# A change to a kernel

A Trainium2 kernel in Tile. Each change is traced through the code before it is run; then its result is given, and at the end why.

## The reference

~~~python
import numpy as np
def setup_inputs():
    batch, seq, dim = 32, 512, 1024
    return {
        "x": np.random.randn(batch, seq, dim).astype(np.float32),
        "eps": 1e-5,
    }
def reference(x: np.ndarray, eps: float) -> np.ndarray:
    mean = np.mean(x, axis=-1, keepdims=True)
    var = np.var(x, axis=-1, keepdims=True)
    return ((x - mean) / np.sqrt(var + eps)).astype(np.float32)
import numpy as _np_drawn
_drawn = setup_inputs
def setup_inputs():
    _np_drawn.random.seed(194170406)
    return _drawn()
~~~

## The kernel

This version passes the check below.

~~~python
from contextlib import ExitStack
import concourse.bass as bass
import concourse.tile as tile
from concourse import bass_utils, mybir
from concourse._compat import with_exitstack
@with_exitstack
def kernel_body(
    ctx: ExitStack,
    tc: tile.TileContext,
    x: bass.AP,
    eps: bass.AP,
    out: bass.AP,
):
    nc = tc.nc
    P = nc.NUM_PARTITIONS
    eps_val = float(eps) if not isinstance(eps, bass.AP) else 1e-5
    x2 = x.flatten_outer_dims()
    o2 = out.flatten_outer_dims()
    N, D = x2.shape
    BN_MAX = nc.vector.BN_STATS_FMAX
    assert D % BN_MAX == 0
    NSUB = D // BN_MAX
    K = 4
    rows_per_tile = P * K
    assert N % rows_per_tile == 0
    ntiles = N // rows_per_tile
    xin = ctx.enter_context(tc.tile_pool(name="xin", bufs=6))
    yout = ctx.enter_context(tc.tile_pool(name="yout", bufs=6))
    st = ctx.enter_context(tc.tile_pool(name="st", bufs=4))
    fdt = mybir.dt.float32
    AF = mybir.ActivationFunctionType
    ALU = mybir.AluOpType
    for t in range(ntiles):
        rows = slice(t * rows_per_tile, (t + 1) * rows_per_tile)
        xt = xin.tile([P, K, D], fdt)
        nc.sync.dma_start(out=xt, in_=x2[rows].rearrange("(p k) d -> p k d", p=P))
        stats = st.tile([P, K, NSUB, 6], fdt)
        mv = st.tile([P, K, 2], fdt)
        for k in range(K):
            for s in range(NSUB):
                nc.vector.bn_stats(
                    out=stats[:, k, s, :],
                    in_=xt[:, k, s * BN_MAX : (s + 1) * BN_MAX],
                )
            nc.vector.bn_aggr(out=mv[:, k, :], in_=stats[:, k, :, :])
        negmean = st.tile([P, K], fdt)
        nc.vector.tensor_scalar_mul(out=negmean, in0=mv[:, :, 0], scalar1=-1.0)
        vpe = st.tile([P, K], fdt)
        nc.vector.tensor_scalar(
            out=vpe, in0=mv[:, :, 1], scalar1=eps_val, scalar2=None, op0=ALU.add
        )
        ivar = st.tile([P, K], fdt)
        nc.vector.reciprocal(out=ivar, in_=vpe)
        rstd = st.tile([P, K], fdt)
        nc.scalar.activation(out=rstd, in_=ivar, func=AF.Sqrt, bias=0.0, scale=1.0)
        nmr = st.tile([P, K], fdt)
        nc.gpsimd.tensor_mul(out=nmr, in0=negmean, in1=rstd)
        yt = yout.tile([P, K, D], fdt)
        for k in range(K):
            nc.scalar.activation(
                out=yt[:, k, :],
                in_=xt[:, k, :],
                func=AF.Identity,
                bias=nmr[:, k : k + 1],
                scale=rstd[:, k : k + 1],
            )
        dst = o2[rows].rearrange("(p k) d -> p k d", p=P)
        nc.scalar.dma_start(out=dst, in_=yt)
_INS = ['x', 'eps']
_OUTS = [((32, 512, 1024), 'float32')]
_NUMBERS = {'eps': 1e-05}
def kernel(**inputs):
    import numpy as _np
    import concourse.bacc as _bacc
    import concourse.tile as _tile
    from concourse import mybir as _mybir
    from concourse.bass_utils import run_bass_kernel_spmd as _run
    nc = _bacc.Bacc("TRN2", target_bir_lowering=False, num_devices=1)
    arrays, args = {}, []
    for name in _INS:
        if name in _NUMBERS:
            args.append(_NUMBERS[name])
            continue
        a = _np.ascontiguousarray(inputs[name])
        if a.dtype.kind in "iu":
            a = a.astype(_np.int64)
        arrays[f"in_{name}_dram"] = a
        args.append(nc.dram_tensor(f"in_{name}_dram", a.shape, _mybir.dt.from_np(a.dtype), kind="ExternalInput").ap())
    for i, (shape, dtype) in enumerate(_OUTS):
        dt = _mybir.dt.from_np(_np.dtype(dtype))
        args.append(nc.dram_tensor(f"out_{i}_dram", shape, dt, kind="ExternalOutput").ap())
    with _tile.TileContext(nc) as tc:
        kernel_body(tc, *args)
    r = _run(nc, [arrays], core_ids=[0])
    got = tuple(r.results[0][f"out_{i}_dram"] for i in range(len(_OUTS)))
    return got[0]
~~~

## The check

Each version is built for the chip and then run in the instruction-level simulator with its race detector on. The run must end, and the outputs must be finite and agree with the reference within bounds. A version can fail by a data race, a semaphore race, a deadlock, NaN or inf, wrong values, a read of memory that it has not written, or a refusal by the build. The simulator fills memory that was never written with NaN and refuses most reads of bytes that still belong to an earlier tile. Tile gives a tile its slot at its first write; tiles of one tag take their slots in the order in which the code first writes them, while other ready work may be reordered; a deadlock over slots is found when the kernel is built.

## Change 1, to the kernel above

~~~diff
--- before.py
+++ after.py
@@ -3,6 +3,8 @@
 import concourse.tile as tile
 from concourse import bass_utils, mybir
 from concourse._compat import with_exitstack
+TILES = (4, 6, 10, 10, 10, 10, 10, 10, 10, 10, 10, 10, 10, 6, 2)
+SLOT, SLOTS = 10, 5
 @with_exitstack
 def kernel_body(
     ctx: ExitStack,
@@ -18,54 +20,149 @@
     o2 = out.flatten_outer_dims()
     N, D = x2.shape
     BN_MAX = nc.vector.BN_STATS_FMAX
-    assert D % BN_MAX == 0
     NSUB = D // BN_MAX
-    K = 4
-    rows_per_tile = P * K
-    assert N % rows_per_tile == 0
-    ntiles = N // rows_per_tile
-    xin = ctx.enter_context(tc.tile_pool(name="xin", bufs=6))
-    yout = ctx.enter_context(tc.tile_pool(name="yout", bufs=6))
-    st = ctx.enter_context(tc.tile_pool(name="st", bufs=4))
+    H = 2 * NSUB
+    assert sum(TILES) * P == N
     fdt = mybir.dt.float32
     AF = mybir.ActivationFunctionType
     ALU = mybir.AluOpType
-    for t in range(ntiles):
-        rows = slice(t * rows_per_tile, (t + 1) * rows_per_tile)
-        xt = xin.tile([P, K, D], fdt)
-        nc.sync.dma_start(out=xt, in_=x2[rows].rearrange("(p k) d -> p k d", p=P))
-        stats = st.tile([P, K, NSUB, 6], fdt)
-        mv = st.tile([P, K, 2], fdt)
+    def sbuf(name, shape):
+        return ctx.enter_context(nc.sbuf_tensor(name, shape, fdt))
+    plan, row, pos = [], 0, 0
+    for K in TILES:
+        at = pos % (SLOT * SLOTS)
+        plan.append((K, row, at, at // SLOT))
+        row += K
+        pos += K
+    ctx.enter_context(tc.tile_critical(no_gpsimd_drain=True))
+    ring = sbuf("ring", [P, SLOT * SLOTS, D])
+    stats = sbuf("stats", [P, SLOT * SLOTS, NSUB, 6])
+    half = sbuf("half", [P, SLOT, 2])
+    dev = sbuf("dev", [P, SLOT, H])
+    ss, nmean, std, rstd, nmr = (
+        sbuf(n, [P, 2, SLOT]) for n in ("ss", "nmean", "std", "rstd", "nmr")
+    )
+    eps_t = sbuf("eps_t", [P, 1])
+    sem = nc.alloc_semaphore
+    places = sorted({(at, K) for K, row, at, slot in plan})
+    landed = {p: sem(f"landed_{p[0]}_{p[1]}") for p in places}
+    stored = {p: sem(f"stored_{p[0]}_{p[1]}") for p in places}
+    taken, pool, act = sem("taken"), sem("pool"), sem("act")
+    def rows_of(a, row, K):
+        return a[row * P : (row + K) * P].rearrange("(p k) d -> p k d", p=P)
+    owner, wait = {}, []
+    count = {p: 0 for p in places}
+    for t, (K, row, at, slot) in enumerate(plan):
+        gone = sorted({owner[r] for r in range(at, at + K) if r in owner})
+        for g in gone:
+            p = plan[g][2], plan[g][0]
+            if g == gone[-1]:
+                break
+            nc.sync.wait_ge(stored[p], 16 * sum(1 for q in plan[: g + 1] if (q[2], q[0]) == p))
+        dma = nc.sync.dma_start(out=ring[:, at : at + K, :], in_=rows_of(x2, row, K))
+        if gone:
+            p = plan[gone[-1]][2], plan[gone[-1]][0]
+            n = sum(1 for q in plan[: gone[-1] + 1] if (q[2], q[0]) == p)
+            dma._wait_ge(stored[p], 16 * n)
+        dma.then_inc(landed[at, K], 16)
+        owner.update((r, t) for r in range(at, at + K))
+    def statistics(K, at):
         for k in range(K):
             for s in range(NSUB):
-                nc.vector.bn_stats(
-                    out=stats[:, k, s, :],
-                    in_=xt[:, k, s * BN_MAX : (s + 1) * BN_MAX],
+                i = nc.vector.bn_stats(
+                    out=stats[:, at + k, s, :],
+                    in_=ring[:, at + k, s * BN_MAX : (s + 1) * BN_MAX],
                 )
-            nc.vector.bn_aggr(out=mv[:, k, :], in_=stats[:, k, :, :])
-        negmean = st.tile([P, K], fdt)
-        nc.vector.tensor_scalar_mul(out=negmean, in0=mv[:, :, 0], scalar1=-1.0)
-        vpe = st.tile([P, K], fdt)
-        nc.vector.tensor_scalar(
-            out=vpe, in0=mv[:, :, 1], scalar1=eps_val, scalar2=None, op0=ALU.add
+                if k == 0 and s == 0:
+                    i._wait_ge(landed[at, K], 16)
+                if k == 0 and s == 1:
+                    i.then_inc(landed[at, K], -16)
+                if k == K - 1 and s == NSUB - 1:
+                    i.then_inc(taken, 1)
+    for K, row, at, slot in plan:
+        statistics(K, at)
+    npool, after_std, ready = 0, [], []
+    def gp(i, own=None, other=None):
+        nonlocal npool
+        if other is not None:
+            i._wait_ge(*other)
+        elif own:
+            i._wait_ge(pool, own)
+        i.then_inc(pool, 1)
+        npool += 1
+        return npool
+    g = nc.gpsimd
+    gp(g.memset(eps_t[:], eps_val))
+    for t, (K, row, at, slot) in enumerate(plan):
+        b = t % 2
+        parts = stats[:, at : at + K].rearrange("p g s (h c) -> p g (s h) c", h=2)
+        mean4, m2 = parts[:, :, :, 1], parts[:, :, :, 2]
+        nm, d, h = nmean[:, b, :K], dev[:, :K], half[:, :K]
+        n = gp(
+            g.tensor_tensor(out=h, in0=mean4[:, :, 0:2], in1=mean4[:, :, 2:4], op=ALU.add),
+            other=(taken, t + 1),
         )
-        ivar = st.tile([P, K], fdt)
-        nc.vector.reciprocal(out=ivar, in_=vpe)
-        rstd = st.tile([P, K], fdt)
-        nc.scalar.activation(out=rstd, in_=ivar, func=AF.Sqrt, bias=0.0, scale=1.0)
-        nmr = st.tile([P, K], fdt)
-        nc.gpsimd.tensor_mul(out=nmr, in0=negmean, in1=rstd)
-        yt = yout.tile([P, K, D], fdt)
+        n = gp(g.tensor_tensor(out=nm, in0=h[:, :, 0], in1=h[:, :, 1], op=ALU.add), n)
+        n = gp(
+            g.tensor_scalar(out=nm, in0=nm, scalar1=-1.0 / H, scalar2=None, op0=ALU.mult), n
+        )
+        n = gp(
+            g.tensor_tensor(
+                out=d, in0=mean4, in1=nm.unsqueeze(2).to_broadcast([P, K, H]), op=ALU.add
+            ),
+            n,
+        )
+        n = gp(g.tensor_mul(out=d, in0=d, in1=d), n)
+        n = gp(
+            g.tensor_scalar(
+                out=d, in0=d, scalar1=float(D // H), scalar2=None, op0=ALU.mult
+            ),
+            n,
+        )
+        n = gp(g.tensor_tensor(out=d, in0=d, in1=m2, op=ALU.add), n)
+        n = gp(g.tensor_tensor(out=h, in0=d[:, :, 0:2], in1=d[:, :, 2:4], op=ALU.add), n)
+        n = gp(
+            g.tensor_tensor(out=ss[:, b, :K], in0=h[:, :, 0], in1=h[:, :, 1], op=ALU.add), n
+        )
+        after_std.append(n)
+        n = gp(
+            g.tensor_scalar(
+                out=rstd[:, b, :K],
+                in0=std[:, b, :K],
+                scalar1=-1.0,
+                scalar2=None,
+                op0=ALU.pow,
+            ),
+            other=(act, row + t + 1),
+        )
+        ready.append(
+            gp(g.tensor_mul(out=nmr[:, b, :K], in0=nm, in1=rstd[:, b, :K]), n)
+        )
+    for t, (K, row, at, slot) in enumerate(plan):
+        b = t % 2
+        nc.scalar.activation(
+            out=std[:, b, :K],
+            in_=ss[:, b, :K],
+            func=AF.Sqrt,
+            bias=eps_t[:],
+            scale=1.0 / D,
+        )._wait_ge(pool, after_std[t]).then_inc(act, 1)
         for k in range(K):
-            nc.scalar.activation(
-                out=yt[:, k, :],
-                in_=xt[:, k, :],
+            i = nc.scalar.activation(
+                out=ring[:, at + k, :],
+                in_=ring[:, at + k, :],
                 func=AF.Identity,
-                bias=nmr[:, k : k + 1],
-                scale=rstd[:, k : k + 1],
-            )
-        dst = o2[rows].rearrange("(p k) d -> p k d", p=P)
-        nc.scalar.dma_start(out=dst, in_=yt)
+                bias=nmr[:, b, k : k + 1],
+                scale=rstd[:, b, k : k + 1],
+            ).then_inc(act, 1)
+            if k == 0:
+                i._wait_ge(pool, ready[t])
+        nc.scalar.dma_start(
+            out=rows_of(o2, row, K), in_=ring[:, at : at + K, :]
+        )._wait_ge(act, row + K + t + 1).then_inc(stored[at, K], 16)
+    for p in places:
+        n = sum(1 for q in plan if (q[2], q[0]) == p)
+        nc.sync.wait_ge(stored[p], 16 * n)
 _INS = ['x', 'eps']
 _OUTS = [((32, 512, 1024), 'float32')]
 _NUMBERS = {'eps': 1e-05}
~~~

### Trace

1. Hunks in order. (a) Module constants `TILES`, `SLOT, SLOTS = 10, 5`. (b) Pools, `K`, `ntiles` and the `D % BN_MAX` assert go; `H = 2 * NSUB`, a plan and a critical section arrive, with raw SBUF tensors `ring`, `stats`, `half`, `dev`, five [P,2,10] tensors and `eps_t`. (c) Semaphores: `landed`/`stored` per place, plus `taken`, `pool`, `act`. (d) SP loads into `ring`. (e) VectorE keeps only `bn_stats`. (f) GpSimd does the aggregation, reciprocal and `nmr`. (g) ScalarE does Sqrt, in-place Identity and the stores. (h) SP waits at the end. No PSUM is touched.

2. Coverage: 4+6+11×10+6+2 = 128 and 128×128 = 16384 = N, so the assert holds. Positions: t0 at 0 (K=4), t1 at 4 (K=6), t2..t5 at 10, 20, 30, 40, t6 at 0, t7..t10 at 10..40, t11 at 0, t12 at 10, t13 at 20 (K=6), t14 at 26 (K=2). Every tile ends at or below row 50. `rows_of` uses the same p,k mapping for load and store, so the output row matches its input row.

3. Space, per partition, with NSUB = 2 (the 0:2 and 2:4 slices need H = 4): `ring` 50×1024×4 = 204800; `stats` 50×2×6×4 = 2400; `half` 80; `dev` 160; five at 80 = 400; `eps_t` 4. Sum 207844 B. The Trainium skill's SBUF page gives 224 KiB less 16 KiB scratch, about 208 KiB. About 5000 B remain; rounding the small tensors to 32 B adds 124 B. It fits.

4. Semaphore count: the places are (0,4), (4,6), (0,10), (10,10), (20,10), (30,10), (40,10), (20,6), (26,2), nine in all. 18 + 3 = 21 semaphores.

5. Does a load overwrite unread or unstored rows? t0..t5 have empty `gone`. t6 has gone [0,1]: `nc.sync.wait_ge(stored[p], ...)` waits on (0,4) at 16, then the DMA itself waits on (4,6) at 16. t7 waits (10,10) at 16. t11 has gone [6] and waits (0,10) at 16. t12 has gone [7]; the sum over `plan[:8]` counts t2 and t7, giving 32. t13 and t14 both have gone [8] and wait (20,10) at 32. Each store reads `ring` after ScalarE finished, and its full 16 means the data has landed. Could two stores on one `stored` mix their partial counts? t7's store follows t7's load, which waited for t2's full 16; at most one is in flight per place.

6. `landed` is reused with a subtraction: `i.then_inc(landed[at, K], -16)`. Place (10,10): t2's load brings 16, the first `bn_stats` waits for 16, the second takes it to 0. t7's load can add only after `stored` of t2, which follows ScalarE, GpSimd, and `taken` from t2's last `bn_stats`. VectorE is strict FIFO, so the subtraction precedes that. The increments and the subtraction are ordered. For K=2, the subtraction (k=0, s=1) and `taken` (k=1, s=1) are on different instructions. Whether the builder encodes a negative amount on a compute instruction is not shown; the skill gives +1 as the compute amount. That leaves a small H risk, with no printed line refusing it.

7. VectorE neighbours: consecutive `bn_stats` write disjoint six-element groups and read only `ring`, so no same-engine hazard arises. Rewriting `stats` rows at t6 comes after t6's load, which followed stores t0 and t1, hence GpSimd's reads of those rows.

8. GpSimd values: `pool` reaches 1 after `memset`, then 11 per tile. Tile 0: the nine-instruction aggregation ends at 10 (`after_std[0]`), pow is 11, `nmr` is 12 (`ready[0]`). Tile 1: 21 and 23. Tile 14 ends at 166. Each consumer waits for its predecessor through `i._wait_ge(pool, own)`, which meets the GpSimd warning about different cores. The exceptions use `other`. The first add waits `taken` and writes `half`; the previous reader of `half`, the `ss` add, was complete before Sqrt, and the previous pow waited on Sqrt. The add may overlap the previous `nmr` multiply, but shares no bytes with it. Pow waits `act`, and Sqrt had waited for `ss`. Its output feeds `nmr` with wait n.

9. ScalarE values: `act` is row + t before tile t; Sqrt makes it row+t+1, exactly pow's wait. Tile 0: Sqrt 1, Identities to 5, store waits 0+4+0+1 = 5. Tile 1: Sqrt 6, store 12. Tile 14: row 126, pow waits 141, store waits 143, the total 128+15. Identity k=0 waits `ready[t]`; later ones follow in FIFO order. `eps_t` was written at `pool` 1, before `after_std[0]` = 10.

10. Two-deep buffers: could pool write `ss[b]` of t+2 before Sqrt t reads? Pow of t+1 waited for Sqrt t+1, later on ScalarE. `rstd[b]` and `nmr[b]` of t+2 are written after `act` ≥ row(t+2)+t+3, which includes every Identity of t and t+1. `std[b]` of t+2 is written after `after_std[t+2]`, later than pow t. `nmean[b]` was last read by `nmr` of t, and the t+2 chain waits past that count.

11. Does anything stall in a circle? Loads wait only on older stores; Sqrt t waits on GpSimd t, which waits on VectorE t; pow t waits on Sqrt t, whose own wait is an earlier GpSimd count. Stores wait on ScalarE work already queued ahead. No cycle is formed.

12. Arithmetic: `parts` merges s (step 6) and h (step 3) into four groups of step 3. nm = −mean of four equal-size means; ss = Σm2 + 256·Σdev², with D//H = 256. Sqrt(ss/1024 + eps), pow −1, and −mean·rstd as bias agree with the reference, given fields (count, mean, M2) per half. The skill does not say that layout. In-place Identity names identical elements, and VectorE had finished reading by `taken`. No GpSimd operand is in PSUM. Whether pow is accepted there is unstated.

13. Weighing: no race, cycle or unwritten read was found. The riskiest new access is t7's reuse of rows 10..19; `dma._wait_ge(stored[p], 16 * n)` closes it. The remaining doubt is builder acceptance of −16 and pow, and the statistics layout. A pass is forecast.

Verdict before the run: it passes the check (chance of passing: 77 in 100).

### Result

The version was refused by the build.

~~~text
AssertionError: tensor_scalar on nc.gpsimd: op0=pow and op1=bypass must each be one of bypass, add, subtract, mult, max, min, is_equal, is_gt, is_ge, is_le, is_lt, the Pool engine's TENSOR_SCALAR op set (neuron-cc: NCC_IXCG966 "Instruction engine check failed (Pool)"; a bit-vector op pair is a Vector-engine-only form there, NCC_IBIR766). not_equal and the bit-vector ops run on nc.vector.tensor_scalar; divide, pow, mod and abs_max on neither engine's tensor_scalar
  line 190, in kernel: kernel_body(tc, *args)
  line 129, in kernel_body: g.tensor_scalar(
~~~

## Trying a fix

Steps 12 and 13 left the acceptance of pow open; the message settles it. Line 129 in kernel_body is the `g.tensor_scalar(` with `op0=ALU.pow` that turns `std` into `rstd`; its single operation gives op1=bypass. Pool's printed TENSOR_SCALAR set holds add and mult but not pow, and the message says that pow runs on neither engine's tensor_scalar, so moving that call to VectorE cannot help. The other `g.tensor_scalar` calls use mult, which the set holds. The repair must supply 1/std before `nmr`. `nc.vector.reciprocal` is taken because the passing kernel already builds it. VectorE must wait for the Sqrt of tile t and then signal GpSimd. If every `bn_stats` stood before the first reciprocal, load 6 would wait for a store that never came, so the reciprocals must be interleaved.

~~~diff
--- before.py
+++ after.py
@@ -48,5 +48,5 @@
     landed = {p: sem(f"landed_{p[0]}_{p[1]}") for p in places}
     stored = {p: sem(f"stored_{p[0]}_{p[1]}") for p in places}
-    taken, pool, act = sem("taken"), sem("pool"), sem("act")
+    taken, pool, act, inv = sem("taken"), sem("pool"), sem("act"), sem("inv")
     def rows_of(a, row, K):
         return a[row * P : (row + K) * P].rearrange("(p k) d -> p k d", p=P)
@@ -80,6 +80,15 @@
                 if k == K - 1 and s == NSUB - 1:
                     i.then_inc(taken, 1)
-    for K, row, at, slot in plan:
+    def invert(t):
+        K, row, at, slot = plan[t]
+        b = t % 2
+        nc.vector.reciprocal(
+            out=rstd[:, b, :K], in_=std[:, b, :K]
+        )._wait_ge(act, row + t + 1).then_inc(inv, 1)
+    for t, (K, row, at, slot) in enumerate(plan):
         statistics(K, at)
+        if t > 0:
+            invert(t - 1)
+    invert(len(plan) - 1)
     npool, after_std, ready = 0, [], []
     def gp(i, own=None, other=None):
@@ -126,16 +135,9 @@
         )
         after_std.append(n)
-        n = gp(
-            g.tensor_scalar(
-                out=rstd[:, b, :K],
-                in0=std[:, b, :K],
-                scalar1=-1.0,
-                scalar2=None,
-                op0=ALU.pow,
-            ),
-            other=(act, row + t + 1),
-        )
         ready.append(
-            gp(g.tensor_mul(out=nmr[:, b, :K], in0=nm, in1=rstd[:, b, :K]), n)
+            gp(
+                g.tensor_mul(out=nmr[:, b, :K], in0=nm, in1=rstd[:, b, :K]),
+                other=(inv, t + 1),
+            )
         )
     for t, (K, row, at, slot) in enumerate(plan):
~~~

No pow remains. Reciprocal t waits `act` at row+t+1, which also covers the Identities of t-2 that read the same `rstd` half; `nmr` then waits `inv` at t+1. GpSimd counts fall to 10 per tile through `npool`, and 22 semaphores are used. With a lag of one tile, statistics t+1 need only stores of older tiles, so no cycle forms. The remaining risk is a fault behind the refused line, in the ScalarE code or the statistics layout. Chance of passing: 83 in 100.

The patched version passed the check.

The run confirms that with the reciprocal on VectorE the version builds and meets the bounds; the patched version was not run on a chip. The patch cures the fault for the check, since the unsupported operation is gone. It gives up part of the change: VectorE no longer runs only `bn_stats`, and from tile 2 on each tile's statistics queue behind a reciprocal that waits for ScalarE. A longer lag for `invert` is untested.

## Why change 1 failed

What decides the case is a rule that the message itself prints: the operation of a `tensor_scalar` has to belong to the op set of the engine that issues it. It is applied while `kernel_body` builds the call, before any wait or value counts. The version before the change was protected because it took the inverse with `nc.vector.reciprocal` and gave GpSimd only `tensor_mul`.

On a chip. The build refuses this version, so no program exists and nothing reaches a chip.

The trace in hindsight. Step 12 left the deciding point open with a true sentence: "Whether pow is accepted there is unstated." Step 13 kept it as a remaining doubt and still forecast a pass. The trace checked the GpSimd operands for PSUM but did not settle whether each operation fits the engine. The printed code showed a new pairing, since no `tensor_scalar` before the change carried `pow`. Listing the op of each GpSimd `tensor_scalar` gives `mult`, `mult` and `pow`, and knowledge of the Pool op set picks out the third.

The other doubts of step 13 were not the fault. The patched version keeps `then_inc(landed[at, K], -16)` and the reading of the statistics fields, and it passed the check with both. The recounted space sum of 207844 B still holds in the patched version, and so does the final `act` value 143. The `pool` value 166 was right for the failing version; with one GpSimd instruction fewer in each of 15 tiles it becomes 151.

To carry over. When a change adds a `tensor_scalar` or moves one to another engine, check its operation against the op set that the builder accepts for the issuing engine; by the message, `pow` is in the set of neither GpSimd nor VectorE.
